# A change to a kernel

A Trainium2 kernel in Tile for eight cores. Each change is traced through the code before it is run; then its result is given, and at the end why.

## The inputs

From the reference program:

~~~python
D_MODEL = 2048
BATCH = 1
SEQ = 256
DEPTH = 1
N_META = 16
HEAD_DIM = 128
FOX_HEADS = 8
SB_HEADS = 8
FOX_WIDTH = FOX_HEADS * HEAD_DIM
SB_WIDTH = SB_HEADS * HEAD_DIM
D_FF = 5632
Q_BLOCK = 128
RMS_EPS = 1e-6
FFN_RESIDUAL_WEIGHT = 0.5
FORGET_BIAS_INIT = 3.0
IN_SIZES = [FOX_WIDTH, FOX_WIDTH, FOX_WIDTH, FOX_HEADS,
            SB_WIDTH, SB_WIDTH, SB_WIDTH,
            D_MODEL, D_MODEL]
IN_PROJ_WIDTH = sum(IN_SIZES)
IN_SPLIT_POINTS = [int(v) for v in np.cumsum(IN_SIZES)[:-1]]
kernel_name = "hybrid_fox_stickbreak_macaron"
_drawn_inputs = setup_float32
def setup_float32(seed: int = 0) -> dict:
    key = jax.random.key(0)
    ks = jax.random.split(key, 20)
    f32 = jnp.float32
    nrm = lambda k, shape, fan_in: jax.random.normal(k, shape, f32) * (fan_in ** -0.5)
    gain = lambda k, shape: 1.0 + 0.02 * jax.random.normal(k, shape, f32)
    return {
        "x": jax.random.normal(ks[0], (BATCH, SEQ, D_MODEL), f32),
        "meta_tokens": jax.random.normal(ks[1], (N_META, D_MODEL), f32),
        "ffn1_norm": gain(ks[2], (DEPTH, D_MODEL)),
        "ffn1_w_gate": nrm(ks[3], (DEPTH, D_MODEL, D_FF), D_MODEL),
        "ffn1_w_up": nrm(ks[4], (DEPTH, D_MODEL, D_FF), D_MODEL),
        "ffn1_w_down": nrm(ks[5], (DEPTH, D_FF, D_MODEL), D_FF),
        "mix_norm": gain(ks[6], (DEPTH, D_MODEL)),
        "w_in": nrm(ks[7], (DEPTH, D_MODEL, IN_PROJ_WIDTH), D_MODEL),
        "b_forget": FORGET_BIAS_INIT + 0.1 * jax.random.normal(ks[8], (DEPTH, FOX_HEADS), f32),
        "fox_q_norm": gain(ks[9], (DEPTH, FOX_HEADS, HEAD_DIM)),
        "fox_k_norm": gain(ks[10], (DEPTH, FOX_HEADS, HEAD_DIM)),
        "w_branch_fox": nrm(ks[11], (DEPTH, FOX_WIDTH, D_MODEL), FOX_WIDTH),
        "w_branch_sb": nrm(ks[12], (DEPTH, SB_WIDTH, D_MODEL), SB_WIDTH),
        "w_out": nrm(ks[13], (DEPTH, D_MODEL, D_MODEL), D_MODEL),
        "ffn2_norm": gain(ks[14], (DEPTH, D_MODEL)),
        "ffn2_w_gate": nrm(ks[15], (DEPTH, D_MODEL, D_FF), D_MODEL),
        "ffn2_w_up": nrm(ks[16], (DEPTH, D_MODEL, D_FF), D_MODEL),
        "ffn2_w_down": nrm(ks[17], (DEPTH, D_FF, D_MODEL), D_FF),
    }
def setup_float32(seed=0):
    import zlib
    import numpy as np
    out = dict(_drawn_inputs(seed))
    spreads = {}
    factors = {'ffn1_norm': 6.221,
     'mix_norm': 5.869,
     'b_forget': 19.374,
     'fox_q_norm': 8.0,
     'fox_k_norm': 8.0,
     'ffn2_norm': 7.493}
    for name, (base, spread) in spreads.items():
        noise = np.random.default_rng([zlib.crc32(name.encode()), seed]).standard_normal(out[name].shape)
        drawn = base * np.exp(spread * noise) if base else spread * noise
        out[name] = __import__('jax').numpy.asarray(drawn.astype(out[name].dtype))
    for name, factor in factors.items():
        out[name] = (out[name] * factor).astype(out[name].dtype)
    return out
def setup_inputs():
    return {k: jnp.asarray(v).astype(jnp.bfloat16) for k, v in setup_float32(0).items()}
~~~

## The kernel

This version passes the check below.

~~~python
import numpy as np
import concourse.bass as bass
import concourse.tile as tile
from concourse import mybir
BF = mybir.dt.bfloat16
F32 = mybir.dt.float32
I32 = mybir.dt.int32
ACT = mybir.ActivationFunctionType
OP = mybir.AluOpType
AX = mybir.AxisListType
ALL = ("core_a", "core_b", "hbm")
EPS = 1e-6
L = 272
NEG = -1.0e30
SCALE = 128 ** -0.5
def input_shard_spec():
    d2 = (None, None, ALL)
    d1 = (None, ALL)
    return {
        "ffn1_w_gate": d2, "ffn1_w_up": d2, "ffn1_w_down": d2,
        "ffn2_w_gate": d2, "ffn2_w_up": d2, "ffn2_w_down": d2,
        "w_branch_fox": d2, "w_branch_sb": d2, "w_out": d2,
        "mix_norm": d1, "ffn2_norm": d1,
    }
def kernel(tc, ins, outs):
    nc = tc.nc
    pid = nc.sync.partition_id()
    pidg = nc.gpsimd.partition_id()
    kinds = np.zeros((8, 128, 6), np.float32)
    kinds[:4, :, 0] = 1.0
    kinds[4:, :, 1] = 1.0
    kinds[:4, :, 2] = 1.0 / 128
    kinds[:4, :, 3] = EPS
    kinds[4:, :, 3] = 1.0
    kinds[:, :, 4:6] = kinds[:, :, 2:4] * 128
    kinds = nc.inline_tensor(kinds, name="head_kind")
    with tc.sbuf_pool(name="sb", bufs=1) as sp, tc.psum_pool(name="ps", bufs=8) as pp:
        shared = {}
        def sh(name, shape):
            shared[name] = sp.tile(shape, BF, name=name)
            return shared[name]
        ha = sh("ha", [128, 8, 2 * L])
        hb = sh("hb", [128, 8, 2 * L])
        hc = sh("hc", [128, 8, L])
        hd = sh("hd", [128, 4, L])
        hA = sh("hA", [128, 8, L])
        hB = sh("hB", [128, 8, L])
        oA = sh("oA", [128, 8, 256])
        oB = sh("oB", [128, 8, 256])
        xg = sh("xg", [128, 16, L])
        pr1 = sp.tile([128, 8, 5], F32, name="pr1")
        pr2 = sp.tile([128, 8, 2], F32, name="pr2")
        aps = [t[:] for t in shared.values()] + [pr1[:], pr2[:]]
        with tc.collective(replica_groups=[list(range(8))], shared_outs=aps, sems=24) as cc:
            with tc.manual_schedule():
                body(tc, nc, ins, outs, sp, pp, cc, pid, pidg, kinds, shared, pr1, pr2)
def body(tc, nc, ins, outs, sp, pp, cc, pid, pidg, kinds, S, pr1, pr2):
    V, A, P, G = nc.vector, nc.scalar, nc.tensor, nc.gpsimd
    ha, hb, hc, hd, hA, hB, oA, oB, xg = (S[n] for n in ("ha", "hb", "hc", "hd", "hA", "hB", "oA", "oB", "xg"))
    sems = list(cc.sems)
    def t(shape, dt, name, tag=None, bufs=None):
        kw = {}
        if tag:
            kw["tag"] = tag
        if bufs:
            kw["bufs"] = bufs
        return sp.tile(shape, dt, name=name, **kw)
    cnt = [0]
    def bank(dt=F32):
        cnt[0] += 1
        return pp.tile([128, 512 if dt == F32 else 1024], dt, name=f"pb{cnt[0]}", tag="bank")
    loads = []
    todo = []
    def after(i, gate):
        tc.add_manual_dep(i.ins, gate.ins.name, mybir.DependencyInfo(mybir.DependencyClass.Sync, mybir.DependencyReason.DATA), reason="send before this load")
    def pump(n, gate=None):
        for _ in range(min(n, len(todo))):
            i = load(*todo.pop(0))
            if gate is not None:
                after(i, gate)
                gate = None
    def later(dst, src):
        todo.append((dst, src))
    def load(dst, src, depth=4):
        i = nc.sync.dma_start(out=dst, in_=src)
        if len(loads) >= depth:
            tc.add_manual_dep(i.ins, loads[-depth].ins.name,
                              mybir.DependencyInfo(mybir.DependencyClass.Sync, mybir.DependencyReason.DATA),
                              reason="bound the loads in flight")
        loads.append(i)
        return i
    def bcast(dst, src, pat, sizes=None):
        s = sems.pop(0)
        kw = {"sizes": sizes} if sizes else {}
        inc = cc.remote_dma_broadcast_einops(dst, src, remote_sem=s, repeat=pat, **kw)
        return lambda: cc.wait_inc(s, inc, acquire=[dst])
    x = ins["x"]
    xv = x[0, :, :].rearrange("(t p) f -> p t f", p=128)
    xt = t([128, 2, 2048], BF, "xt", "x8")
    xm = t([32, 2048], BF, "xm", "w4")
    nc.scalar.dma_start(out=xm[0:16, :], in_=ins["meta_tokens"][:, :])
    nc.scalar.dma_start(out=xm[16:17, :], in_=ins["ffn1_norm"][:, :])
    w1 = []
    XC = ((0, 2), (2, 4), (4, 8), (8, 12), (12, 16))
    for c in range(4):
        w = t([128, 4, 2, 256], BF, f"ffn1w1{c}", f"w1{c}")
        for k0, k1 in XC:
            if k0 // 4 != c:
                continue
            nc.sync.dma_start(out=xt[:, :, k0 * 128:k1 * 128], in_=xv[:, :, k0 * 128:k1 * 128])
            for s, nm in enumerate(("ffn1_w_gate", "ffn1_w_up")):
                q = nc.scalar if k1 <= 4 else nc.sync
                q.dma_start(out=w[:, k0 - 4 * c:k1 - 4 * c, s, :], in_=ins[nm][0, k0 * 128:k1 * 128, 0:256].rearrange("(k p) n -> p k n", p=128))
        w1.append([w[:, k, :, :] for k in range(4)])
    w1 = [k for c in w1 for k in c]
    warm = t([128, 512], BF, "warm", "pT0")
    V.memset(warm[:], 0.0)
    ident = t([128, 128], BF, "ident")
    identf = t([128, 128], F32, "identf")
    onesb = t([128, 128], BF, "onesb")
    mfox = t([128, 128], BF, "mfox", "snd0")
    msb = t([128, 128], BF, "msb", "snd1")
    mask = t([128, 128], BF, "mask")
    tri = t([128, L], BF, "tri")
    kd = t([128, 6], F32, "kd")
    for idt in (ident, identf):
        G.memset(idt[:], 0.0)
        G.affine_select(out=idt[:], in_=idt[:], compare_op=OP.not_equal, fill=1.0, base=0, pattern=[[-1, 128]], channel_multiplier=1)
    V.memset(onesb[:], 1.0)
    G.memset(mfox[:], 0.0)
    G.affine_select(out=mfox[:], in_=mfox[:], compare_op=OP.is_ge, fill=NEG, base=0, pattern=[[-1, 128]], channel_multiplier=1)
    G.memset(msb[:], 0.0)
    G.affine_select(out=msb[:], in_=msb[:], compare_op=OP.is_gt, fill=NEG, base=0, pattern=[[-1, 128]], channel_multiplier=1)
    def gu1_load(p, load=load):
        w1 = []
        for c in range(2):
            w = t([128, 8, 2, 256], BF, f"{p}w1{c}", f"wqk{c}")
            for h in range(2):
                for s, nm in enumerate((f"{p}_w_gate", f"{p}_w_up")):
                    r0 = c * 1024 + h * 512
                    load(w[:, 4 * h:4 * h + 4, s, :], ins[nm][0, r0:r0 + 512, 0:256].rearrange("(k p) n -> p k n", p=128))
            w1 += [w[:, k, :, :] for k in range(8)]
        return w1
    def gu2_load(p, load=load):
        w2 = []
        for c in range(4):
            w = t([128, 4, 960], BF, f"{p}w2{c}", f"w2{c}")
            for h in range(2):
                for s, nm in enumerate((f"{p}_w_gate", f"{p}_w_up")):
                    r0 = c * 512 + h * 256
                    load(w[:, 2 * h:2 * h + 2, s * 512:s * 512 + 448], ins[nm][0, r0:r0 + 256, 256:704].rearrange("(k p) n -> p k n", p=128))
            w2.append(w)
        return w2
    def pair_up(w2):
        for w in w2:
            V.tensor_copy(w[:, :, 448:512], w[:, :, 896:960])
    G.memset(tri[:], 1.0)
    G.affine_select(out=tri[:], in_=tri[:], compare_op=OP.is_ge, fill=0.0, base=0, pattern=[[1, L]], channel_multiplier=-1)
    def rest_load(p, d):
        wr = ins[f"{p}_w_down"][0, :, :].rearrange("(r q) n -> r q n", q=704)
        for r in range(8):
            G.dma_start(out=d[r * 16:(r + 1) * 16, :, :], in_=wr[r, 640:704, :].rearrange("(c p) n -> p c n", p=16))
    def down_load(p, load=load):
        w = ins[f"{p}_w_down"][0, :, :].rearrange("(r q) n -> q r n", q=704)
        tiles = []
        for j in range(5):
            d = t([128, 8, 256], BF, f"{p}wd{j}", f"wd{j}")
            for h in range(2):
                load(d[:, 4 * h:4 * h + 4, :], w[j * 128:(j + 1) * 128, 4 * h:4 * h + 4, :])
            tiles.append(d)
        d = t([128, 4, 256], BF, f"{p}wdr", "wdr")
        tiles.append(d)
        return tiles
    wi = ins["w_in"][0, :, :].rearrange("(r m p) n -> p m r n", m=2, p=128)
    xo = t([128, 2, 256], BF, "xo")
    xmo = t([16, 256], BF, "xmo")
    wf = t([128, 2, 8, 2], BF, "wf")
    small = t([128, 10], BF, "small")
    h0 = (pidg % 4) * 2
    G.dma_start(out=xo[:], in_=xv[:, :, bass.ds(pidg * 256, 256)])
    G.dma_start(out=xmo[:], in_=ins["meta_tokens"][:, bass.ds(pidg * 256, 256)])
    G.dma_start(out=small[:, 0:2], in_=ins["mix_norm"][:, :].rearrange("a (m p) -> (a p) m", p=128))
    G.dma_start(out=small[:, 2:4], in_=ins["ffn2_norm"][:, :].rearrange("a (m p) -> (a p) m", p=128))
    G.dma_start(out=kd[:], in_=kinds[bass.ds(pidg, 1), :, :].rearrange("a p c -> (a p) c"))
    G.dma_start(out=small[:, 4:6], in_=ins["fox_q_norm"][0, bass.ds(h0, 2), :].rearrange("a p -> p a"))
    G.dma_start(out=small[:, 6:8], in_=ins["fox_k_norm"][0, bass.ds(h0, 2), :].rearrange("a p -> p a"))
    G.dma_start(out=small[:, 8:10], in_=ins["b_forget"][:, bass.ds(h0, 2)].broadcast_to([128, 2]))
    w2 = gu2_load("ffn1")
    pw = bank()
    for _ in range(7):
        P.matmul(pw[:], lhsT=warm[:, 0:128], rhs=warm[:], start=True, stop=True)
    pm = bank(BF)
    for k in range(16):
        P.transpose(pm[:, 18 * k:18 * k + 17], xm[0:17, k * 128:(k + 1) * 128], ident[0:17, 0:17])
    pmv = pm[:, 0:288].rearrange("p (k c) -> p k c", c=18)
    S1 = t([128, 4], F32, "S1")
    V.memset(S1[:], 1.0)
    A.activation(oB[0:16, :, :].rearrange("p r f -> p (r f)"), xm[0:16, :], ACT.Square, accum_out=S1[0:16, 2:3])
    g1 = t([128, 16], F32, "g1")
    V.tensor_copy(g1[:], pmv[:, :, 16])
    V.tensor_tensor(xg[:, :, 0:16], pmv[:, :, 0:16], g1[:].rearrange("p (k a) -> p k a", a=1).broadcast_to([128, 16, 16]), op=OP.mult)
    S1c = t([128, 2, 5], F32, "S1c")
    junk = oA[:].rearrange("p r f -> p (r f)")
    def xpose(q):
        k0, k1 = XC[q]
        px = [bank(BF), bank(BF)]
        for k in range(k1 - k0):
            for tt in range(2):
                P.transpose(px[k % 2][:, k // 2 * 256 + tt * 128:k // 2 * 256 + tt * 128 + 128], xt[:, tt, (k0 + k) * 128:(k0 + k + 1) * 128], ident[:])
        for k in range(k1 - k0):
            kk = k0 + k
            src = px[k % 2][:, k // 2 * 256:k // 2 * 256 + 256]
            if k % 2 == 0:
                V.tensor_scalar(xg[:, kk, 16:L], src, g1[:, kk:kk + 1], None, op0=OP.mult)
            else:
                A.activation(xg[:, kk, 16:L], src, ACT.Copy, scale=g1[:, kk:kk + 1])
    def xsquare(q):
        k0, k1 = XC[q]
        for tt in range(2):
            A.activation(junk[:, 0:(k1 - k0) * 128], xt[:, tt, k0 * 128:k1 * 128], ACT.Square, accum_out=S1c[:, tt, q:q + 1])
    def rsqrt(dst, src, n, name, pre=None, fill=()):
        xe = t([128, n], F32, name + "xe", "nrxe%d" % n)
        ti = t([128, n], I32, name + "ti", "nrti%d" % n)
        t1 = t([128, n], F32, name + "t1", "nrt1%d" % n)
        if pre is not None:
            V.tensor_scalar(xe[:], src, pre, EPS, op0=OP.mult, op1=OP.add)
            src = xe[:]
        V.tensor_scalar(ti[:], src.bitcast(I32), 1, None, op0=OP.logical_shift_right)
        V.tensor_scalar(dst.bitcast(I32), ti[:], -1.0, float(0x5F3759DF), op0=OP.mult, op1=OP.add)
        for i in range(2):
            if i < len(fill):
                fill[i]()
            V.tensor_tensor(t1[:], dst, dst, op=OP.mult)
            V.scalar_tensor_tensor(t1[:], t1[:], -0.5, src, op0=OP.mult, op1=OP.mult)
            V.scalar_tensor_tensor(dst, t1[:], 1.5, dst, op0=OP.add, op1=OP.mult)
        return src
    def diags(r, cols, name, tag="diag", parts=1):
        out = []
        for i, (c, off, n) in enumerate(cols):
            ds = [t([128, n], BF, f"{name}d{i}{q}", f"{tag}{i}{q}") for q in range(parts)]
            V.tensor_scalar(ds[0][:], ident[:, 0:n], r[:, c:c + 1], None, op0=OP.mult)
            if parts == 2:
                V.scalar_tensor_tensor(ds[1][:], ident[:, 0:n], r[:, c:c + 1], ds[0][:], op0=OP.mult, op1=OP.subtract)
            out.append((ds, off, n))
        return out
    def spread_mm(dst, ds):
        for q, d in enumerate(ds):
            P.matmul(dst, lhsT=onesb[:], rhs=d[:], start=q == 0, stop=q == len(ds) - 1)
    def spread(ds, name, width, places=None, tag="rb", bufs=2):
        ps = None if places else bank()
        rb = t([128, width], F32, name, tag, bufs=bufs)
        for i, (d, off, n) in enumerate(ds):
            dst = places[i][:, 0:n] if places else ps[:, off:off + n]
            spread_mm(dst, d)
            if places:
                A.copy(rb[:, off:off + n], dst)
        if not places:
            A.copy(rb[:], ps[:, 0:width])
        return rb
    own = [t([128, 2, L], BF, "own0"), t([128, 2, L], BF, "own1"), t([128, L], BF, "own2"), t([64, L], BF, "own3")]
    def glu(dst, pg, pu, rbg, rbu, np_, n, name):
        tg = t([128, L], F32, name + "tg", "tg", bufs=2)
        vu = t([128, L], F32, name + "vu", "vu", bufs=2)
        V.tensor_tensor(tg[0:np_, 0:n], pg, rbg, op=OP.mult)
        A.activation(tg[0:np_, 0:n], tg[0:np_, 0:n], ACT.Silu)
        V.tensor_tensor(vu[0:np_, 0:n], pu, rbu, op=OP.mult)
        V.tensor_tensor(dst, tg[0:np_, 0:n], vu[0:np_, 0:n], op=OP.mult)
    def ffn_gu(p, w1, w2, wd, pass1, rhs, n, get_rb):
        b1 = [bank() for _ in range(4)]
        def step1(k, off, wd, ap):
            for j in range(2):
                for s in range(2):
                    P.matmul(b1[2 * j + s][:, off:off + wd], lhsT=w1[k][:, s, j * 128:(j + 1) * 128], rhs=ap, start=k == 0, stop=k == 15)
        pass1(step1)
        b2 = [bank() for _ in range(4)]
        rb = None
        b3 = None
        lag = 6 if p == "ffn1" else 16
        at = 1 if p == "ffn1" else 5
        def step3(k):
            for i, c in ((2, 384), (0, 256), (1, 768)):
                P.matmul(b3[i][:, 0:n], lhsT=w2[k // 4][:, k % 4, c:c + 128], rhs=rhs(k), start=k == 0, stop=k == 15)
        for k in range(16):
            for j in range(2):
                for s in range(2):
                    P.matmul(b2[2 * j + s][:, 0:n], lhsT=w2[k // 4][:, k % 4, s * 512 + j * 128:s * 512 + (j + 1) * 128], rhs=rhs(k), start=k == 0, stop=k == 15)
            if k == at:
                rb = get_rb([b[:, 272:512] for b in b1])
                for j in range(2):
                    glu(own[0][:, j, 0:n], b1[2 * j][:, 0:n], b1[2 * j + 1][:, 0:n], rb[:, 0:n], rb[:, 0:n], 128, n, f"{p}a{j}")
                if lag < 16:
                    pair_up(w2)
            if k >= lag:
                if b3 is None:
                    b3 = [bank() for _ in range(3)]
                step3(k - lag)
        if p == "ffn2":
            rest_load(p, wd[5])
        w_a = bcast(ha[:, :, 0:2 * n].rearrange("p r (j f) -> p r j f", j=2), own[0][:, :, 0:n], "R p j f -> S p R j f")
        if lag == 16:
            pair_up(w2)
        for j in range(2):
            glu(own[1][:, j, 0:n], b2[2 * j][:, 0:n], b2[2 * j + 1][:, 0:n], rb[:, 0:n], rb[:, 0:n], 128, n, f"{p}b{j}")
        w_b = bcast(hb[:, :, 0:2 * n].rearrange("p r (j f) -> p r j f", j=2), own[1][:, :, 0:n], "R p j f -> S p R j f")
        w_a()
        if lag < 16:
            for k in range(16 - lag, 16):
                step3(k)
        else:
            b3 = [bank() for _ in range(3)]
            for k in range(16):
                P.matmul(b3[2][:, 0:n], lhsT=w2[k // 4][:, k % 4, 384:512], rhs=rhs(k), start=k == 0, stop=k == 15)
        glu(own[3][:, 0:n], b3[2][0:64, 0:n], b3[2][64:128, 0:n], rb[0:64, 0:n], rb[64:128, 0:n], 64, n, f"{p}d")
        w_d = bcast(hd[:, :, 0:n], own[3][:, 0:n], "R (c p) f -> S (R p) c f", {"p": 16})
        if lag == 16:
            for i in range(2):
                for k in range(16):
                    P.matmul(b3[i][:, 0:n], lhsT=w2[k // 4][:, k % 4, 256 + 512 * i:384 + 512 * i], rhs=rhs(k), start=k == 0, stop=k == 15)
        w_b()
        glu(own[2][:, 0:n], b3[0][:, 0:n], b3[1][:, 0:n], rb[:, 0:n], rb[:, 0:n], 128, n, f"{p}c")
        w_c = bcast(hc[:, :, 0:n], own[2][:, 0:n], "R p f -> S p R f")
        w_d()
        w_c()
    def hid_tiles(n):
        out = []
        for h, base in ((ha, 0), (hb, 2)):
            for j in range(2):
                for r in range(8):
                    out.append((base + j, r, h[:, r, j * n:(j + 1) * n]))
        for c in range(4):
            out.append((5, c, hd[:, c, 0:n]))
        for r in range(8):
            out.append((4, r, hc[:, r, 0:n]))
        return out
    r1 = t([128, 4], F32, "r1")
    d1 = []
    def ffn1_pass1(step):
        xpose(0)
        xsquare(0)
        for q, (k0, k1) in enumerate(XC):
            for k in range(k0, k1):
                step(k, 0, L, xg[:, k, :])
                if k == (k0 + k1) // 2 - 1 and q < 4:
                    xpose(q + 1)
                    xsquare(q + 1)
        V.tensor_reduce(S1[:, 0:2], S1c[:], axis=AX.X, op=OP.add)
        rsqrt(r1[:, 0:3], S1[:, 0:3], 3, "n1", pre=1.0 / 2048)
        d1.extend(diags(r1, [(0, 16, 128), (1, 144, 128), (2, 0, 16)], "rb1", parts=2))
    wd1 = down_load("ffn1")
    rest_load("ffn1", wd1[5])
    ffn_gu("ffn1", w1, w2, wd1, ffn1_pass1, lambda k: xg[:, k, :], L, lambda pl: spread(d1, "rb1", L, pl))
    sm = t([128, 10], F32, "sm")
    V.tensor_copy(sm[:], small[:])
    gq = t([128, 8], F32, "gq")
    V.tensor_scalar(gq[:, 0:4], sm[:, 0:4], 0.5, None, op0=OP.mult)
    V.tensor_tensor(gq[:, 4:6], sm[:, 4:6], sm[:, 6:8], op=OP.mult)
    V.tensor_scalar(gq[:, 4:6], gq[:, 4:6], kd[:, 0:1], kd[:, 1:2], op0=OP.mult, op1=OP.add)
    V.tensor_scalar(mask[:], mfox[:], kd[:, 0:1], None, op0=OP.mult)
    V.scalar_tensor_tensor(mask[:], msb[:], kd[:, 1:2], mask[:], op0=OP.mult, op1=OP.add)
    V.tensor_scalar(gq[:, 6:7], kd[:, 0:1], NEG, None, op0=OP.mult)
    pr = bank(BF)
    for m in range(2):
        P.transpose(pr[:, m * 272:m * 272 + 16], xmo[:, m * 128:(m + 1) * 128], ident[0:16, 0:16])
        for tt in range(2):
            P.transpose(pr[:, m * 272 + 16 + tt * 128:m * 272 + 144 + tt * 128], xo[:, tt, m * 128:(m + 1) * 128], ident[:])
    xres = t([128, 2, L], F32, "xres", "xres")
    xresg = t([128, 2, L], F32, "xresg", "hg")
    for m in range(2):
        A.copy(xres[:, m, :], pr[:, m * 272:(m + 1) * 272])
        A.activation(xresg[:, m, :], pr[:, m * 272:(m + 1) * 272], ACT.Copy, scale=sm[:, m:m + 1])
    wqk = [t([128, 8, 3, 256], BF, f"wqk{m}", f"wqk{m}") for m in range(2)]
    wgt = [[t([128, 8, 256], BF, f"wgt{m}{i}", f"w1{2 * m + i}") for i in range(2)] for m in range(2)]
    for m in range(2):
        load(wf[:, m, :, :], wi[:, m, :, bass.ds(pid * 2 + 3072, 2)])
    col0 = pid * 256 + (pid // 4) * 2056
    for m in range(2):
        for i in (1, 0, 2):
            for h in range(2):
                load(wqk[m][:, 4 * h:4 * h + 4, i, :], wi[:, m, 4 * h:4 * h + 4, bass.ds(col0 + 1024 * i, 256)])
    for i, o in enumerate((6152, 8200)):
        for m in range(2):
            for h in range(2):
                load(wgt[m][i][:, 4 * h:4 * h + 4, :], wi[:, m, 4 * h:4 * h + 4, bass.ds(pid * 256 + o, 256)])
    wbr = [t([128, 8, 256], BF, f"wbr{i}", ("w4", "w4b")[i]) for i in range(2)]
    for i, nm in enumerate(("w_branch_fox", "w_branch_sb")):
        v = ins[nm][0, :, :].rearrange("(r p) n -> p r n", p=128)
        for h in range(2):
            load(wbr[i][:, 4 * h:4 * h + 4, :], v[:, 4 * h:4 * h + 4, :])
    wo = t([128, 16, 256], BF, "wo", "x8")
    for h in range(4):
        load(wo[:, 4 * h:4 * h + 4, :], ins["w_out"][0, h * 512:(h + 1) * 512, :].rearrange("(k p) n -> p k n", p=128))
    w1b = gu1_load("ffn2", later)
    w2b = gu2_load("ffn2", later)
    pump(10)
    hs = t([128, 2, L], BF, "hs")
    h1res = t([128, 2, L], F32, "h1res")
    sqh = t([128, 2, L], BF, "sqh", "sqh")
    HT = hid_tiles(L)
    w_h = []
    pds = [bank(), bank()]
    def down1(m, lo, hi):
        for i in range(lo, hi):
            wt, r, ap = HT[i]
            P.matmul(pds[m][:, 0:L], lhsT=wd1[wt][:, r, m * 128:(m + 1) * 128], rhs=ap, start=i == 0, stop=i == 43)
    down1(0, 0, 16)
    down1(1, 0, 16)
    down1(0, 16, 44)
    for m in range(2):
        pd = pds[m]
        if m == 1:
            down1(1, 16, 44)
        V.scalar_tensor_tensor(hs[:, m, :], pd[:, 0:L], gq[:, m:m + 1], xresg[:, m, :], op0=OP.mult, op1=OP.add)
        w_h.append(bcast((hA, hB)[m][:], hs[:, m, :], "R p f -> S p R f"))
        V.scalar_tensor_tensor(h1res[:, m, :], pd[:, 0:L], 0.5, xres[:, m, :], op0=OP.mult, op1=OP.add)
        A.activation(sqh[:, m, :], h1res[:, m, :], ACT.Square)
        if m == 1:
            w_h[0]()
    kt = [(0, 128), (128, 128), (256, 16)]
    QT = [(16, 144), (144, 272)]
    h1g = t([128, 2, L], F32, "h1g", "hg")
    bq = [bank() for _ in range(6)]
    pq = bank()
    sown = t([128, 5], F32, "sown")
    V.memset(sown[:], 256.0)
    TG = [(16, 128), (144, 128)] + kt
    HH = (hA, hB)
    def proj(m, i):
        for r in range(8):
            P.matmul(bq[i][:, 0:L], lhsT=wqk[m][:, r, i // 2, (i % 2) * 128:(i % 2) * 128 + 128], rhs=HH[m][:, r, :], start=m == 0 and r == 0, stop=m == 1 and r == 7)
    for n_, i in enumerate((2, 3, 0, 1, 4, 5)):
        proj(0, i)
        if n_ == 1:
            for c, (o, n) in enumerate(TG):
                for m in range(2):
                    P.matmul(pq[0:n, c:c + 1], lhsT=sqh[:, m, o:o + n], rhs=onesb[:, 0:1], start=m == 0, stop=m == 1)
            V.tensor_copy(sown[:, 0:4], pq[:, 0:4])
            V.tensor_copy(sown[0:16, 4:5], pq[0:16, 4:5])
            w_s = bcast(pr1[:], sown[:], "R p f -> S p R f")
            w_h[1]()
            w_s()
    for m in range(2):
        G.tensor_scalar(h1g[:, m, :], h1res[:, m, :], sm[:, 2 + m:3 + m], None, op0=OP.mult)
    ssum = t([128, 5], F32, "ssum")
    ms2 = t([128, 5], F32, "ms2")
    r2 = t([128, 5], F32, "r2")
    mse = t([128, 5], F32, "mse")
    V.tensor_reduce(ssum[:], pr1[:].rearrange("p r c -> p c r"), axis=AX.X, op=OP.add)
    V.tensor_scalar(ms2[:], ssum[:], 1.0 / 2048, EPS, op0=OP.mult, op1=OP.add)
    rsqrt(r2[:], ms2[:], 5, "n2")
    V.tensor_scalar(mse[:, 0:2], ms2[:, 0:2], kd[:, 5:6], None, op0=OP.mult)
    V.tensor_scalar(mse[:, 2:5], ms2[:, 2:5], kd[:, 3:4], None, op0=OP.mult)
    d2 = diags(r2, [(2, 0, 128), (3, 128, 128), (4, 256, 16)], "rb2", "diagc", 2)
    sqq = t([128, 4, L], BF, "sqq")
    qk = t([128, 4, L], BF, "qk")
    vT = t([128, 2, L], BF, "vT", "sqh")
    sfk = t([128, 6], F32, "sfk")
    sfq = t([128, 4], F32, "sfq")
    fk = t([128, 6], F32, "fk")
    fq = t([128, 4], F32, "fq")
    kraw = [t([128, L], F32, f"kraw{h}", f"Tb{h}") for h in range(2)]
    pfl = bank()
    fl = t([128, 3, 2], F32, "fl")
    spf = t([128, 3, 2], F32, "spf")
    sph = t([128, 2, 3, 2], BF, "sph")
    V.memset(sfk[:], 1.0)
    V.memset(fl[:], 0.0)
    def flogit(c):
        o, n = kt[c]
        for kk in range(16):
            m, r = kk // 8, kk % 8
            P.matmul(pfl[0:n, 2 * c:2 * c + 2], lhsT=HH[m][:, r, o:o + n], rhs=wf[:, m, r, :], start=kk == 0, stop=kk == 15)
    def post(i):
        A.activation(sqq[:, i, :], bq[i][:, 0:L], ACT.Square)
        if i < 2:
            A.activation(qk[:, i, :], bq[i][:, 0:L], ACT.Copy, scale=gq[:, 4 + i:5 + i])
        else:
            A.copy(kraw[i - 2][:], bq[i][:, 0:L])
    proj(1, 2)
    post(2)
    flogit(0)
    proj(1, 3)
    post(3)
    flogit(1)
    flogit(2)
    for h in range(2):
        for c, (o, n) in enumerate(kt):
            cc_ = 16 + 2 * h + c if c < 2 else 20 + h
            P.matmul(pq[0:n, cc_:cc_ + 1], lhsT=sqq[:, 2 + h, o:o + n], rhs=onesb[:, 0:1], start=True, stop=True)
    V.tensor_tensor(fl[:, 0:2, :], pfl[:, 0:4].rearrange("p (a b) -> p a b", a=2), r2[:, 2:4].rearrange("p (a b) -> p a b", b=1).broadcast_to([128, 2, 2]), op=OP.mult)
    V.tensor_scalar(fl[0:16, 2, :], pfl[0:16, 4:6], r2[0:16, 4:5], None, op0=OP.mult)
    V.tensor_tensor(fl[:], fl[:], sm[:, 8:10].rearrange("p (a b) -> p a b", a=1).broadcast_to([128, 3, 2]), op=OP.add)
    A.activation(spf[:], fl[:], ACT.Softplus, scale=-1.0)
    for h in range(2):
        V.scalar_tensor_tensor(sfk[:, 2 * h:2 * h + 2], pq[:, 16 + 2 * h:18 + 2 * h], kd[:, 2:3], mse[:, 2:4], op0=OP.mult, op1=OP.add)
    V.scalar_tensor_tensor(sfk[0:16, 4:6], pq[0:16, 20:22], kd[0:16, 2:3], mse[0:16, 4:5].broadcast_to([16, 2]), op0=OP.mult, op1=OP.add)
    proj(1, 0)
    post(0)
    G.tensor_scalar(spf[:], spf[:], kd[:, 0:1], None, op0=OP.mult)
    G.tensor_copy(sph[:, 0, :, :], spf[:])
    G.tensor_tensor(sph[:, 1, :, :], spf[:], sph[:, 0, :, :], op=OP.subtract)
    rsqrt(fk[:], sfk[:], 6, "n3")
    dk = []
    for h in range(2):
        dk.append(diags(fk, [(2 * h, 0, 128), (2 * h + 1, 128, 128), (4 + h, 256, 16)], f"fk{h}", ("diag", "diagb")[h]))
    proj(1, 1)
    post(1)
    D = []
    for h in range(2):
        pD = bank()
        n_ = 0
        for c, (o, n) in enumerate(kt):
            for part in range(2):
                P.matmul(pD[:, o:L], lhsT=sph[:, part, c, h:h + 1].broadcast_to([128, 128]), rhs=tri[:, 0:L - o], start=n_ == 0, stop=n_ == 5)
                n_ += 1
        D.append(t([128, L], F32, f"D{h}"))
        A.copy(D[h][:], pD[:, 0:L])
    for h in range(2):
        for c, (o, n) in enumerate(QT):
            P.matmul(pq[:, 32 + 2 * h + c:33 + 2 * h + c], lhsT=sqq[:, h, o:o + 128], rhs=onesb[:, 0:1], start=True, stop=True)
    pks = []
    for h in range(2):
        pk = bank()
        for d, off, n in dk[h]:
            spread_mm(pk[:, off:off + n], d)
        pks.append(pk)
    for h in range(2):
        V.scalar_tensor_tensor(sfq[:, 2 * h:2 * h + 2], pq[:, 32 + 2 * h:34 + 2 * h], kd[:, 4:5], mse[:, 0:2], op0=OP.mult, op1=OP.add)
    def kscale(h):
        return lambda: V.tensor_tensor(qk[:, 2 + h, :], kraw[h][:], pks[h][:, 0:L], op=OP.mult)
    rsqrt(fq[:], sfq[:], 4, "n5", fill=(kscale(0), kscale(1)))
    proj(1, 4)
    A.copy(vT[:, 0, :], bq[4][:, 0:L])
    sig = [t([128, 2, 2, 128], F32, f"sig{i}", ("tgt", "sgb")[i]) for i in range(2)]
    pg = [None, None]
    def gate_mm(half, i, m2, parts=(0, 1)):
        if pg[half] is None:
            pg[half] = bank()
        c = 2 * i + m2
        o = QT[half][0]
        for kk in range(8 * parts[0], 8 * parts[-1] + 8):
            m, r = kk // 8, kk % 8
            P.matmul(pg[half][:, c * 128:(c + 1) * 128], lhsT=wgt[m][i][:, r, m2 * 128:(m2 + 1) * 128], rhs=HH[m][:, r, o:o + 128], start=kk == 0, stop=kk == 15)
    def gate_out(half):
        o = QT[half][0]
        i_ = V.tensor_tensor(sig[half][:].rearrange("p a b c -> p (a b) c"), pg[half][:].rearrange("p (a c) -> p a c", a=4), rb2[:, o:o + 128].rearrange("p (a c) -> p a c", a=1).broadcast_to([128, 4, 128]), op=OP.mult)
        A.activation(sig[half][:], sig[half][:], ACT.Tanh, scale=0.5)
        return i_
    Vt = [t([128, 3, 128], BF, f"V{i}") for i in range(2)]
    pvb = []
    def vtrans(h):
        pv = bank(BF)
        for j, (o, n) in enumerate(kt):
            P.transpose(pv[0:n, j * 128:(j + 1) * 128], vT[:, h, o:o + n], ident[:])
        pvb.append(pv)
    def vscale(h):
        for j, (o, n) in enumerate(kt):
            A.activation(Vt[h][0:n, j, :], pvb[h][0:n, j * 128:(j + 1) * 128], ACT.Copy, scale=r2[0:n, 2 + j:3 + j])
    pl = []
    zo = (0, 144)
    for h in range(2):
        b = bank()
        for i, (o, nk) in enumerate(QT):
            c = zo[i]
            P.matmul(b[:, c:c + nk], lhsT=qk[:, h, o:o + 128], rhs=qk[:, 2 + h, 0:nk], start=True, stop=False)
            P.matmul(b[:, c + o:c + o + 128], lhsT=ident[:], rhs=mask[:], start=False, stop=True)
        pl.append(b)
    proj(1, 5)
    A.copy(vT[:, 1, :], bq[5][:, 0:L])
    T = [[t([128, L], F32, f"T{i}{h}", (("tg", "vu")[h] if i == 0 else f"Tb{h}"), bufs=2 if i == 0 else 1) for h in range(2)] for i in range(2)]
    sp_ = [[t([128, L], F32, f"sp{i}{h}", f"sp{i}{h}") for h in range(2)] for i in range(2)]
    e_ = [[t([128, L], BF, f"e{i}{h}", f"e{i}{h}") for h in range(2)] for i in range(2)]
    mx = t([128, 4], F32, "mx")
    su = t([128, 4], F32, "su")
    def logits(i, h):
        o, nk = QT[i]
        V.scalar_tensor_tensor(T[i][h][:, 0:nk], pl[h][:, zo[i]:zo[i] + nk], fq[:, 2 * h + i:2 * h + i + 1], D[h][:, 0:nk], op0=OP.mult, op1=OP.add)
        A.activation(sp_[i][h][:, 0:nk], T[i][h][:, 0:nk], ACT.Softplus, scale=kd[:, 1:2], bias=gq[:, 6:7])
    def rowmax(i):
        nk = QT[i][1]
        for h in range(2):
            V.tensor_reduce(mx[:, 2 * i + h:2 * i + h + 1], T[i][h][:, 0:nk], axis=AX.X, op=OP.max)
        V.tensor_scalar(mx[:, 2 * i:2 * i + 2], mx[:, 2 * i:2 * i + 2], kd[:, 0:1], None, op0=OP.mult)
    def weights(i):
        nk = QT[i][1]
        for h in range(2):
            r_ = sp_[i][h][:, 0:nk][:, ::-1]
            V.tensor_tensor_scan(r_, r_, r_, mx[:, 2 * i + h:2 * i + h + 1], op0=OP.add, op1=OP.bypass)
            if i == 1 and h == 0:
                normalize(0)
                etrans(0)
        for h in range(2):
            V.tensor_tensor(T[i][h][:, 0:nk], T[i][h][:, 0:nk], sp_[i][h][:, 0:nk], op=OP.subtract)
            A.activation(e_[i][h][:, 0:nk], T[i][h][:, 0:nk], ACT.Exp, accum_out=su[:, 2 * i + h:2 * i + h + 1])
    def normalize(i):
        nk = QT[i][1]
        s = su[:, 2 * i:2 * i + 2]
        V.tensor_scalar(s, s, kd[:, 0:1], kd[:, 1:2], op0=OP.mult, op1=OP.add)
        V.reciprocal(s, s)
        for h in range(2):
            V.tensor_scalar(e_[i][h][:, 0:nk], e_[i][h][:, 0:nk], su[:, 2 * i + h:2 * i + h + 1], None, op0=OP.mult)
    w_o = []
    sent = []
    pT = [t([128, 2, 3, 128], BF, f"pT{i}", f"pT{i}") for i in range(2)]
    def key_tiles(i):
        nk = QT[i][1]
        return [(a, min(n, nk - a)) for a, n in kt if a < nk]
    def etrans(i):
        kts = key_tiles(i)
        nf = len(kts) - 1
        for h in range(2):
            pt = bank(BF)
            for j, (a, n) in enumerate(kts):
                P.transpose(pt[0:n, j * 128:(j + 1) * 128], e_[i][h][:, a:a + n], ident[:])
            cp = A.copy if (i == 0 or h == 1) else V.tensor_copy
            ptv = pt[:, 0:384].rearrange("p (j c) -> p j c", j=3)
            cp(pT[i][:, h, 0:nf, :], ptv[:, 0:nf, :])
            cp(pT[i][0:16, h, nf, :], ptv[0:16, nf, :])
    def attend(i):
        po = bank()
        os_ = t([128, 2, 128], BF, f"os{i}", f"snd{i}")
        kts = key_tiles(i)
        for h in range(2):
            for j, (a, n) in enumerate(kts):
                P.matmul(po[:, h * 128:(h + 1) * 128], lhsT=Vt[h][0:n, a // 128, :], rhs=pT[i][0:n, h, j, :], start=j == 0, stop=j == len(kts) - 1)
        sent.append(A.copy(os_[:], po[:, 0:256].rearrange("p (a b) -> p a b", a=2)))
        w_o.append(bcast((oA, oB)[i][:].rearrange("p r (a b) -> p r a b", a=2), os_[:], "R p a b -> S p R a b"))
    for i in range(2):
        for h in range(2):
            logits(i, h)
    gate_mm(0, 0, 0)
    rowmax(0)
    weights(0)
    vtrans(0)
    vtrans(1)
    rb2 = spread(d2, "rb2", L)
    vscale(0)
    vscale(1)
    gate_mm(0, 0, 1)
    gate_mm(0, 1, 0)
    rowmax(1)
    weights(1)
    gate_mm(0, 1, 1, (0,))
    attend(0)
    normalize(1)
    gate_mm(0, 1, 1, (1,))
    gate_mm(1, 0, 0)
    etrans(1)
    gate_mm(1, 0, 1)
    attend(1)
    gate_out(0)
    pump(3, sent[1])
    w_o[0]()
    w_o[1]()
    mg = [ha[:, :, 0:256], hb[:, :, 0:256]]
    waits = []
    for i in range(2):
        pb = [bank(), bank()]
        o = (oA, oB)[i]
        ms_ = t([128, 2, 128], BF, f"ms{i}", f"snd{i}")
        ta = t([128, 2, 128], F32, f"ta{i}", "sp00")
        tb = t([128, 2, 128], F32, f"tb{i}", "sp01")
        if i == 1:
            gate_mm(1, 1, 0)
            gate_mm(1, 1, 1)
            pump(2, gate_out(1))
        for m in range(2):
            for s in range(2):
                for kk in range(8):
                    r, j = 4 * s + kk // 2, kk % 2
                    P.matmul(pb[s][:, m * 128:(m + 1) * 128], lhsT=wbr[s][:, kk, m * 128:(m + 1) * 128], rhs=o[:, r, j * 128:(j + 1) * 128], start=kk == 0, stop=kk == 7)
        for m in range(2):
            c = slice(m * 128, (m + 1) * 128)
            V.scalar_tensor_tensor(ta[:, m, :], sig[i][:, 0, m, :], 1.0, pb[0][:, c], op0=OP.add, op1=OP.mult)
            V.scalar_tensor_tensor(tb[:, m, :], sig[i][:, 1, m, :], 1.0, pb[1][:, c], op0=OP.add, op1=OP.mult)
            add_ = V.tensor_tensor(ms_[:, m, :], ta[:, m, :], tb[:, m, :], op=OP.add)
            waits.append(bcast(mg[i][:, :, c], ms_[:, m, :], "R p b -> S p R b"))
    pump(1, add_)
    for w in waits:
        w()
    h2res = t([128, 2, 256], F32, "h2res", "tgt")
    xgf = xg[:].rearrange("p a b -> p (a b)")
    h2 = [xgf[:, i * 2048:(i + 1) * 2048].rearrange("p (r j f) -> p r j f", r=8, j=2) for i in range(2)]
    h2both = xgf[:, 0:4096].rearrange("p (h r j f) -> p r j h f", h=2, r=8, j=2)
    sqh2 = t([128, 2, 256], BF, "sqh2", "sqh")
    waits = []
    for i in range(2):
        po = bank()
        for m in range(2):
            for q in range(16):
                r, j = q % 8, q // 8
                kk = 2 * r + j
                P.matmul(po[:, m * 128:(m + 1) * 128], lhsT=wo[:, kk, m * 128:(m + 1) * 128], rhs=mg[i][:, r, j * 128:(j + 1) * 128], start=q == 0, stop=q == 15)
        h2s = t([128, 2, 128], BF, f"h2s{i}", f"snd{i}")
        c0 = 16 + i * 128
        for m in range(2):
            V.scalar_tensor_tensor(h2s[:, m, :], po[:, m * 128:(m + 1) * 128], gq[:, 2 + m:3 + m], h1g[:, m, c0:c0 + 128], op0=OP.mult, op1=OP.add)
        waits.append(bcast(h2[i], h2s[:], "R p j f -> S p R j f"))
        i_ = V.scalar_tensor_tensor(h2res[:, :, i * 128:(i + 1) * 128], po[:, 0:256].rearrange("p (a b) -> p a b", a=2), 0.5, h1res[:, :, c0:c0 + 128], op0=OP.mult, op1=OP.add)
        A.activation(sqh2[:, :, i * 128:(i + 1) * 128], h2res[:, :, i * 128:(i + 1) * 128], ACT.Square)
        if i == 1:
            wd2 = down_load("ffn2", later)
        pump((2, 99)[i], i_)
    for w in waits:
        w()
    def ffn2_pass1(step):
        for k in range(16):
            step(k, 0, 128, h2[0][:, k // 2, k % 2, :])
            if k == 10:
                pq = bank()
                for i in range(2):
                    for m in range(2):
                        P.matmul(pq[:, i:i + 1], lhsT=sqh2[:, m, i * 128:(i + 1) * 128], rhs=onesb[:, 0:1], start=m == 0, stop=m == 1)
                sown2 = t([128, 2], F32, "sown2")
                V.tensor_copy(sown2[:], pq[:, 0:2])
                bcast(pr2[:], sown2[:], "R p f -> S p R f")()
        for k in range(16):
            step(k, 128, 128, h2[1][:, k // 2, k % 2, :])
        s3 = t([128, 2], F32, "s3")
        V.tensor_reduce(s3[:], pr2[:].rearrange("p r c -> p c r"), axis=AX.X, op=OP.add)
        r3 = t([128, 2], F32, "r3")
        rsqrt(r3[:], s3[:], 2, "n4", pre=1.0 / 2048)
        d4.extend(diags(r3, [(0, 0, 128), (1, 128, 128)], "rb3", parts=2))
    d4 = []
    ffn_gu("ffn2", w1b, w2b, wd2, ffn2_pass1, lambda k: h2both[:, k // 2, k % 2, :, :], 256, lambda pl: spread(d4, "rb3", 256, pl))
    res = t([128, 2, 256], F32, "res", "xres")
    for i in range(2):
        pr_ = bank()
        for m in range(2):
            P.transpose(pr_[:, m * 128:(m + 1) * 128], h2res[:, m, i * 128:(i + 1) * 128], identf[:])
        A.copy(res[:, i, :], pr_[:, 0:256])
    HT = hid_tiles(256)
    out = outs[0]
    parts = ((0, 0, 256, oA), (1, 0, 128, oB), (1, 128, 128, hA))
    for n_, (i, c0, cn, rt) in enumerate(parts):
        pd = bank()
        for q, (wt, r, ap) in enumerate(HT):
            P.matmul(pd[:, 0:cn], lhsT=ap[:, i * 128:(i + 1) * 128], rhs=wd2[wt][:, r, c0:c0 + cn], start=q == 0, stop=q == 43)
        fo = t([128, 256], BF, f"fo{n_}", ("snd0", "snd1", "e00")[n_])
        V.scalar_tensor_tensor(fo[:, 0:cn], pd[:, 0:cn], 0.5, res[:, i, c0:c0 + cn], op0=OP.mult, op1=OP.add)
        fin = rt[:, :, 0:cn]
        bcast(fin, fo[:, 0:cn], "R p f -> S p R f")()
        nc.sync.dma_start(out=out[0, i * 128:(i + 1) * 128, :].rearrange("p (r f) -> p r f", r=8)[:, :, c0:c0 + cn], in_=fin)
~~~

## The check

Each version is built for the chip and then run in the instruction-level simulator with its race detector on. The run must end, and the outputs must be finite and agree with the reference within bounds. A version can fail by a data race, a semaphore race, a deadlock, NaN or inf, wrong values, a read of memory that it has not written, or a refusal by the build. The simulator fills memory that was never written with NaN and refuses most reads of bytes that still belong to an earlier tile. Tile gives a tile its slot at its first write; tiles of one tag take their slots in the order in which the code first writes them, while other ready work may be reordered; a deadlock over slots is found when the kernel is built.

## Change 1, to the kernel above

~~~diff
--- before.py
+++ after.py
@@ -98,25 +98,21 @@
     xv = x[0, :, :].rearrange("(t p) f -> p t f", p=128)
     xt = t([128, 2, 2048], BF, "xt", "x8")
     xm = t([32, 2048], BF, "xm", "w4")
-    nc.scalar.dma_start(out=xm[0:16, :], in_=ins["meta_tokens"][:, :])
+    nc.sync.dma_start(out=xm[0:16, :], in_=ins["meta_tokens"][:, :])
     nc.scalar.dma_start(out=xm[16:17, :], in_=ins["ffn1_norm"][:, :])
     w1 = []
-    XC = ((0, 2), (2, 4), (4, 8), (8, 12), (12, 16))
     for c in range(4):
+        nc.sync.dma_start(out=xt[:, :, c * 512:(c + 1) * 512], in_=xv[:, :, c * 512:(c + 1) * 512])
         w = t([128, 4, 2, 256], BF, f"ffn1w1{c}", f"w1{c}")
-        for k0, k1 in XC:
-            if k0 // 4 != c:
-                continue
-            nc.sync.dma_start(out=xt[:, :, k0 * 128:k1 * 128], in_=xv[:, :, k0 * 128:k1 * 128])
-            for s, nm in enumerate(("ffn1_w_gate", "ffn1_w_up")):
-                q = nc.scalar if k1 <= 4 else nc.sync
-                q.dma_start(out=w[:, k0 - 4 * c:k1 - 4 * c, s, :], in_=ins[nm][0, k0 * 128:k1 * 128, 0:256].rearrange("(k p) n -> p k n", p=128))
+        for s, nm in enumerate(("ffn1_w_gate", "ffn1_w_up")):
+            nc.sync.dma_start(out=w[:, :, s, :], in_=ins[nm][0, c * 512:(c + 1) * 512, 0:256].rearrange("(k p) n -> p k n", p=128))
         w1.append([w[:, k, :, :] for k in range(4)])
     w1 = [k for c in w1 for k in c]
     warm = t([128, 512], BF, "warm", "pT0")
     V.memset(warm[:], 0.0)
     ident = t([128, 128], BF, "ident")
     identf = t([128, 128], F32, "identf")
+    onesf = t([128, 128], F32, "onesf")
     onesb = t([128, 128], BF, "onesb")
     mfox = t([128, 128], BF, "mfox", "snd0")
     msb = t([128, 128], BF, "msb", "snd1")
@@ -126,6 +122,7 @@
     for idt in (ident, identf):
         G.memset(idt[:], 0.0)
         G.affine_select(out=idt[:], in_=idt[:], compare_op=OP.not_equal, fill=1.0, base=0, pattern=[[-1, 128]], channel_multiplier=1)
+    V.memset(onesf[:], 1.0)
     V.memset(onesb[:], 1.0)
     G.memset(mfox[:], 0.0)
     G.affine_select(out=mfox[:], in_=mfox[:], compare_op=OP.is_ge, fill=NEG, base=0, pattern=[[-1, 128]], channel_multiplier=1)
@@ -199,25 +196,23 @@
     g1 = t([128, 16], F32, "g1")
     V.tensor_copy(g1[:], pmv[:, :, 16])
     V.tensor_tensor(xg[:, :, 0:16], pmv[:, :, 0:16], g1[:].rearrange("p (k a) -> p k a", a=1).broadcast_to([128, 16, 16]), op=OP.mult)
-    S1c = t([128, 2, 5], F32, "S1c")
+    S1c = t([128, 2, 4], F32, "S1c")
     junk = oA[:].rearrange("p r f -> p (r f)")
     def xpose(q):
-        k0, k1 = XC[q]
         px = [bank(BF), bank(BF)]
-        for k in range(k1 - k0):
+        for k in range(4):
             for tt in range(2):
-                P.transpose(px[k % 2][:, k // 2 * 256 + tt * 128:k // 2 * 256 + tt * 128 + 128], xt[:, tt, (k0 + k) * 128:(k0 + k + 1) * 128], ident[:])
-        for k in range(k1 - k0):
-            kk = k0 + k
+                P.transpose(px[k % 2][:, k // 2 * 256 + tt * 128:k // 2 * 256 + tt * 128 + 128], xt[:, tt, (q * 4 + k) * 128:(q * 4 + k + 1) * 128], ident[:])
+        for k in range(4):
+            kk = q * 4 + k
             src = px[k % 2][:, k // 2 * 256:k // 2 * 256 + 256]
             if k % 2 == 0:
                 V.tensor_scalar(xg[:, kk, 16:L], src, g1[:, kk:kk + 1], None, op0=OP.mult)
             else:
                 A.activation(xg[:, kk, 16:L], src, ACT.Copy, scale=g1[:, kk:kk + 1])
     def xsquare(q):
-        k0, k1 = XC[q]
         for tt in range(2):
-            A.activation(junk[:, 0:(k1 - k0) * 128], xt[:, tt, k0 * 128:k1 * 128], ACT.Square, accum_out=S1c[:, tt, q:q + 1])
+            A.activation(junk[:, 0:512], xt[:, tt, q * 512:(q + 1) * 512], ACT.Square, accum_out=S1c[:, tt, q:q + 1])
     def rsqrt(dst, src, n, name, pre=None, fill=()):
         xe = t([128, n], F32, name + "xe", "nrxe%d" % n)
         ti = t([128, n], I32, name + "ti", "nrti%d" % n)
@@ -237,15 +232,15 @@
     def diags(r, cols, name, tag="diag", parts=1):
         out = []
         for i, (c, off, n) in enumerate(cols):
-            ds = [t([128, n], BF, f"{name}d{i}{q}", f"{tag}{i}{q}") for q in range(parts)]
-            V.tensor_scalar(ds[0][:], ident[:, 0:n], r[:, c:c + 1], None, op0=OP.mult)
+            ds = [t([128, n], F32 if parts == 1 else BF, f"{name}d{i}{q}", f"{tag}{i}{q}") for q in range(parts)]
+            V.tensor_scalar(ds[0][:], (identf if parts == 1 else ident)[:, 0:n], r[:, c:c + 1], None, op0=OP.mult)
             if parts == 2:
                 V.scalar_tensor_tensor(ds[1][:], ident[:, 0:n], r[:, c:c + 1], ds[0][:], op0=OP.mult, op1=OP.subtract)
             out.append((ds, off, n))
         return out
     def spread_mm(dst, ds):
         for q, d in enumerate(ds):
-            P.matmul(dst, lhsT=onesb[:], rhs=d[:], start=q == 0, stop=q == len(ds) - 1)
+            P.matmul(dst, lhsT=(onesf if len(ds) == 1 else onesb)[:], rhs=d[:], start=q == 0, stop=q == len(ds) - 1)
     def spread(ds, name, width, places=None, tag="rb", bufs=2):
         ps = None if places else bank()
         rb = t([128, width], F32, name, tag, bufs=bufs)
@@ -258,13 +253,18 @@
             A.copy(rb[:], ps[:, 0:width])
         return rb
     own = [t([128, 2, L], BF, "own0"), t([128, 2, L], BF, "own1"), t([128, L], BF, "own2"), t([64, L], BF, "own3")]
-    def glu(dst, pg, pu, rbg, rbu, np_, n, name):
-        tg = t([128, L], F32, name + "tg", "tg", bufs=2)
-        vu = t([128, L], F32, name + "vu", "vu", bufs=2)
-        V.tensor_tensor(tg[0:np_, 0:n], pg, rbg, op=OP.mult)
-        A.activation(tg[0:np_, 0:n], tg[0:np_, 0:n], ACT.Silu)
-        V.tensor_tensor(vu[0:np_, 0:n], pu, rbu, op=OP.mult)
-        V.tensor_tensor(dst, tg[0:np_, 0:n], vu[0:np_, 0:n], op=OP.mult)
+    def glu(jobs, rb, n, name):
+        tiles = []
+        for i, (dst, pg, pu, np_, u0) in enumerate(jobs):
+            tg = t([128, L], F32, f"{name}tg{i}", "tg", bufs=2)
+            vu = t([128, L], F32, f"{name}vu{i}", "vu", bufs=2)
+            V.tensor_tensor(tg[0:np_, 0:n], pg, rb[0:np_, 0:n], op=OP.mult)
+            A.activation(tg[0:np_, 0:n], tg[0:np_, 0:n], ACT.Silu)
+            V.tensor_tensor(vu[0:np_, 0:n], pu, rb[u0:u0 + np_, 0:n], op=OP.mult)
+            tiles.append((dst, tg, vu, np_))
+        for dst, tg, vu, np_ in tiles:
+            last = V.tensor_tensor(dst, tg[0:np_, 0:n], vu[0:np_, 0:n], op=OP.mult)
+        return last
     def ffn_gu(p, w1, w2, wd, pass1, rhs, n, get_rb):
         b1 = [bank() for _ in range(4)]
         def step1(k, off, wd, ap):
@@ -275,8 +275,8 @@
         b2 = [bank() for _ in range(4)]
         rb = None
         b3 = None
-        lag = 6 if p == "ffn1" else 16
-        at = 1 if p == "ffn1" else 5
+        lag = 8 if p == "ffn1" else 16
+        at = 4 if p == "ffn1" else 5
         def step3(k):
             for i, c in ((2, 384), (0, 256), (1, 768)):
                 P.matmul(b3[i][:, 0:n], lhsT=w2[k // 4][:, k % 4, c:c + 128], rhs=rhs(k), start=k == 0, stop=k == 15)
@@ -286,8 +286,7 @@
                     P.matmul(b2[2 * j + s][:, 0:n], lhsT=w2[k // 4][:, k % 4, s * 512 + j * 128:s * 512 + (j + 1) * 128], rhs=rhs(k), start=k == 0, stop=k == 15)
             if k == at:
                 rb = get_rb([b[:, 272:512] for b in b1])
-                for j in range(2):
-                    glu(own[0][:, j, 0:n], b1[2 * j][:, 0:n], b1[2 * j + 1][:, 0:n], rb[:, 0:n], rb[:, 0:n], 128, n, f"{p}a{j}")
+                glu([(own[0][:, j, 0:n], b1[2 * j][:, 0:n], b1[2 * j + 1][:, 0:n], 128, 0) for j in range(2)], rb, n, p + "a")
                 if lag < 16:
                     pair_up(w2)
             if k >= lag:
@@ -299,8 +298,7 @@
         w_a = bcast(ha[:, :, 0:2 * n].rearrange("p r (j f) -> p r j f", j=2), own[0][:, :, 0:n], "R p j f -> S p R j f")
         if lag == 16:
             pair_up(w2)
-        for j in range(2):
-            glu(own[1][:, j, 0:n], b2[2 * j][:, 0:n], b2[2 * j + 1][:, 0:n], rb[:, 0:n], rb[:, 0:n], 128, n, f"{p}b{j}")
+        glu([(own[1][:, j, 0:n], b2[2 * j][:, 0:n], b2[2 * j + 1][:, 0:n], 128, 0) for j in range(2)], rb, n, p + "b")
         w_b = bcast(hb[:, :, 0:2 * n].rearrange("p r (j f) -> p r j f", j=2), own[1][:, :, 0:n], "R p j f -> S p R j f")
         w_a()
         if lag < 16:
@@ -310,17 +308,18 @@
             b3 = [bank() for _ in range(3)]
             for k in range(16):
                 P.matmul(b3[2][:, 0:n], lhsT=w2[k // 4][:, k % 4, 384:512], rhs=rhs(k), start=k == 0, stop=k == 15)
-        glu(own[3][:, 0:n], b3[2][0:64, 0:n], b3[2][64:128, 0:n], rb[0:64, 0:n], rb[64:128, 0:n], 64, n, f"{p}d")
+        glu([(own[3][:, 0:n], b3[2][0:64, 0:n], b3[2][64:128, 0:n], 64, 64)], rb, n, p + "d")
         w_d = bcast(hd[:, :, 0:n], own[3][:, 0:n], "R (c p) f -> S (R p) c f", {"p": 16})
         if lag == 16:
             for i in range(2):
                 for k in range(16):
                     P.matmul(b3[i][:, 0:n], lhsT=w2[k // 4][:, k % 4, 256 + 512 * i:384 + 512 * i], rhs=rhs(k), start=k == 0, stop=k == 15)
         w_b()
-        glu(own[2][:, 0:n], b3[0][:, 0:n], b3[1][:, 0:n], rb[:, 0:n], rb[:, 0:n], 128, n, f"{p}c")
+        last = glu([(own[2][:, 0:n], b3[0][:, 0:n], b3[1][:, 0:n], 128, 0)], rb, n, p + "c")
         w_c = bcast(hc[:, :, 0:n], own[2][:, 0:n], "R p f -> S p R f")
         w_d()
         w_c()
+        return last
     def hid_tiles(n):
         out = []
         for h, base in ((ha, 0), (hb, 2)):
@@ -337,18 +336,18 @@
     def ffn1_pass1(step):
         xpose(0)
         xsquare(0)
-        for q, (k0, k1) in enumerate(XC):
-            for k in range(k0, k1):
-                step(k, 0, L, xg[:, k, :])
-                if k == (k0 + k1) // 2 - 1 and q < 4:
+        for q in range(4):
+            for k in range(4):
+                step(q * 4 + k, 0, L, xg[:, q * 4 + k, :])
+                if k == 1 and q < 3:
                     xpose(q + 1)
                     xsquare(q + 1)
         V.tensor_reduce(S1[:, 0:2], S1c[:], axis=AX.X, op=OP.add)
         rsqrt(r1[:, 0:3], S1[:, 0:3], 3, "n1", pre=1.0 / 2048)
-        d1.extend(diags(r1, [(0, 16, 128), (1, 144, 128), (2, 0, 16)], "rb1", parts=2))
+        d1.extend(diags(r1, [(0, 16, 128), (1, 144, 128), (2, 0, 16)], "rb1"))
     wd1 = down_load("ffn1")
     rest_load("ffn1", wd1[5])
-    ffn_gu("ffn1", w1, w2, wd1, ffn1_pass1, lambda k: xg[:, k, :], L, lambda pl: spread(d1, "rb1", L, pl))
+    hid_last = ffn_gu("ffn1", w1, w2, wd1, ffn1_pass1, lambda k: xg[:, k, :], L, lambda pl: spread(d1, "rb1", L, pl))
     sm = t([128, 10], F32, "sm")
     V.tensor_copy(sm[:], small[:])
     gq = t([128, 8], F32, "gq")
@@ -371,7 +370,9 @@
     wqk = [t([128, 8, 3, 256], BF, f"wqk{m}", f"wqk{m}") for m in range(2)]
     wgt = [[t([128, 8, 256], BF, f"wgt{m}{i}", f"w1{2 * m + i}") for i in range(2)] for m in range(2)]
     for m in range(2):
-        load(wf[:, m, :, :], wi[:, m, :, bass.ds(pid * 2 + 3072, 2)])
+        i_ = load(wf[:, m, :, :], wi[:, m, :, bass.ds(pid * 2 + 3072, 2)])
+        if m == 0:
+            after(i_, hid_last)
     col0 = pid * 256 + (pid // 4) * 2056
     for m in range(2):
         for i in (1, 0, 2):
@@ -425,8 +426,9 @@
     TG = [(16, 128), (144, 128)] + kt
     HH = (hA, hB)
     def proj(m, i):
+        lo = 16 if i < 2 else 0
         for r in range(8):
-            P.matmul(bq[i][:, 0:L], lhsT=wqk[m][:, r, i // 2, (i % 2) * 128:(i % 2) * 128 + 128], rhs=HH[m][:, r, :], start=m == 0 and r == 0, stop=m == 1 and r == 7)
+            P.matmul(bq[i][:, lo:L], lhsT=wqk[m][:, r, i // 2, (i % 2) * 128:(i % 2) * 128 + 128], rhs=HH[m][:, r, lo:L], start=m == 0 and r == 0, stop=m == 1 and r == 7)
     for n_, i in enumerate((2, 3, 0, 1, 4, 5)):
         proj(0, i)
         if n_ == 1:
@@ -470,9 +472,10 @@
             m, r = kk // 8, kk % 8
             P.matmul(pfl[0:n, 2 * c:2 * c + 2], lhsT=HH[m][:, r, o:o + n], rhs=wf[:, m, r, :], start=kk == 0, stop=kk == 15)
     def post(i):
-        A.activation(sqq[:, i, :], bq[i][:, 0:L], ACT.Square)
+        lo = 16 if i < 2 else 0
+        A.activation(sqq[:, i, lo:L], bq[i][:, lo:L], ACT.Square)
         if i < 2:
-            A.activation(qk[:, i, :], bq[i][:, 0:L], ACT.Copy, scale=gq[:, 4 + i:5 + i])
+            A.activation(qk[:, i, lo:L], bq[i][:, lo:L], ACT.Copy, scale=gq[:, 4 + i:5 + i])
         else:
             A.copy(kraw[i - 2][:], bq[i][:, 0:L])
     proj(1, 2)
~~~

### Trace

1. The hunks, in order.
 - `xm` meta rows move to the sync queue. `XC` is removed; the x and `w1{c}` loads become four 512-wide chunks, all on sync.
 - New `onesf` [128,128] F32, written by `V.memset`.
 - `S1c` shrinks to [128,2,4]; `xpose` and `xsquare` run 4 columns of k per q.
 - `diags` with parts 1 gives F32 tiles from `identf`; `spread_mm` picks `onesf` for a single part.
 - `glu` takes a job list, tags "tg" and "vu" (bufs 2), and returns the last multiply.
 - `lag` 6 to 8, `at` 1 to 4 for ffn1.
 - rb1 diagonals become one F32 part instead of two BF.
 - The first `wf` load waits on `hid_last`.
 - `proj` and `post` skip columns 0..15 for i<2.

2. Input loads. c=0 writes `xt[:, :, 0:512]`, c=3 writes 1536:2048, so all 2048 columns are covered. `w[:, :, s, :]` for s=0,1 fills [128,4,2,256] from rows c*512..c*512+511, giving k 0..3. `w1` still flattens to 16 entries. The two `xm` DMAs write rows 0..15 and row 16, disjoint, and the transposes read `xm[0:17]`. Different queues give no order between them, and none is needed between disjoint rows. Is a leftover use of `XC` possible? `xpose`, `xsquare` and `ffn1_pass1` are all rewritten, and no other printed line names it.

3. Pass 1. `xpose(0)` runs before `step(0)`. At q=0, k=1 it calls `xpose(1)`, at q=2, k=1 `xpose(3)`; q=3 calls none. Step indices run 0..15, start at 0 and stop at 15. In a px bank the last write ends at 1*256+128+128=512 of 1024 elements. `xg[:, kk, 16:L]` is written for kk 0..15 and columns 0..15 by the earlier `tensor_tensor`. `S1c` columns 0..3 are written for both tt before the `tensor_reduce`; no fifth, unwritten column is left. `junk[:, 0:512]` fits in 2048.

4. PSUM banks in ffn1. First writes: pw, pm, two px, four b1 is eight. `xpose(1)` takes banks of pw and pm, whose uses were traced earlier, and later px reuse released px banks. b2 takes four more. At k=4 `get_rb` writes `b[:, 272:512]` of b1. Does `start=True` there damage the b1 sums? As the Trainium skill says of PSUM, the first matmul of a group clears written-bits over the bank, not data; b1 had its stop at k=15 of pass 1, so columns 0..271 are intact. `glu` then reads b1 in the same trip, freeing the banks before b3 is first written at k=8. No cycle: nothing b1's release needs lies behind step3.

5. Lag. k=8..15 give `step3(0..7)`, then `range(8, 16)` gives 8..15. `pair_up` is called at k=4, before `step3(0)` reads columns 384:512, which include the copied 448:512. Columns 512..767 read by b2 are not what it alters.

6. `glu`. For two jobs V runs tg0, vu0, tg1, vu1, mul0, mul1. Can the two live tiles starve a slot? Tags "tg" and "vu" have two slots each; the next call's first write waits only for mul0 and mul1, earlier in V's order. For the 64-row job u0=64, so `pu` at 64:128 pairs with `rb[64:128]` as before, and the output lands in rows 0:64. Operands are the same pairs, one from PSUM.

7. F32 diagonals. `identf` has its writer in the `ident, identf` loop, `onesf` its memset. rb1: len(ds)=1, so lhsT and rhs are both F32; fk0 and fk1 likewise. d2 and d4 pass parts 2, so they pair BF with `onesb`. No mixed-dtype matmul arises. Values are only more exact than one BF part. Tag "diag00" holds F32 then, for rb3, BF; the slot takes the maximum.

8. Space, in bytes per partition, each tile padded to 32. Shared and pr: 49760. x8, w4, w4b, w1*: 32768, giving 82528. pT: 3072, 85600. ident, identf, onesf, onesb, snd, mask, tri, kd: 3392, 88992. wqk 24576, w2 30720, wd and wdr 22528: 166816. xo, xmo, wf, small 1632; own 3264; tg, vu, rb 6528: 178240. xres, hg, hs, h1res, sqh 8704; sqq, qk 4352; Tb, D 4352; tgt, sgb 4096; V 1536; sp 4352; e 2176: 207808. Diagonals: diag 512+512+64+256+256=1600, diagb 1088, diagc 1088, so 3776: 211584. Small tiles, counting even the never-written `xe` ones: 1280, so 212864. The skill's SBUF page gives 224 less 16 KiB, about 208 KiB, which is 212992. It fits by 128 bytes. The old kernel was 1536 lower (onesf 512, diagonals 1056, less 32 for `S1c`). A builder reservation beyond the descriptor scratch is not shown.

9. `after(i_, hid_last)`. Does a sync-queue load held for the last ffn1 multiply block something that multiply needs? Its inputs come from w2, `xg` and rb; the loads of x, w2 and the first five wd1 tiles stand earlier on sync. The multiply also follows `w_b()`, whose sends are traced before the new load. The gate points backward in code order, as in `pump`, so no cycle forms on any core.

10. Skipped columns. `proj(m, 0)` writes `bq[0][:, 16:272]`; `post(0)` reads 16:272 and fills `sqq` and `qk` there. Readers with h<2: `sqq[:, h, o:o+128]` and `qk[:, h, o:o+128]` with o=16 and 144, ending at 272. Nothing reads 0:16 of those rows. The key tiles, i=2,3, and v keep lo=0, and their readers from 0 are served.

11. Weighing. Values, ordering, slots and banks all close. The riskiest new access is the F32 pair `onesf` and `ds[0]`, closed by `V.memset(onesf[:], 1.0)` and the parts test in both helpers. The remaining exposure is a build refusal for space, where the sum leaves 128 bytes. The forecast is that the version should pass.

Verdict before the run: it passes the check (chance of passing: 81 in 100).

### Result

The version was refused by the build.

~~~text
ValueError: Not enough space for pool "sb" with 207.875 kb per partition, max_allocated=0 in MemoryType.SB. There was 207.8740234375 kb per partition left
Pool allocated at kernel.py:42
~~~

## Trying a fix

The message says that pool "sb" needs 207.875 kb per partition, which is 212864 bytes, while 207.8740234375 kb, or 212863 bytes, is left: one byte too few. Step 8 adds up the same 212864, but sets it against 212992. The change added 1536 bytes net: `onesf` 512, the F32 diagonals 1056, less 32 for `S1c`; the kernel before it took 211328. At least one padded unit of 32 bytes has to go. `rsqrt` makes `xe` at every call, although only calls with `pre` write or read it. The calls for n2, n3 and n5 pass none, so tags "nrxe5", "nrxe6" and "nrxe4" hold 32 unused bytes each. Making `xe` inside the `pre` branch frees 96 bytes and keeps every new F32 tile; narrowing a diagonal would undo part of the change.

~~~diff
--- before.py
+++ after.py
@@ -215,8 +215,8 @@
             A.activation(junk[:, 0:512], xt[:, tt, q * 512:(q + 1) * 512], ACT.Square, accum_out=S1c[:, tt, q:q + 1])
     def rsqrt(dst, src, n, name, pre=None, fill=()):
-        xe = t([128, n], F32, name + "xe", "nrxe%d" % n)
         ti = t([128, n], I32, name + "ti", "nrti%d" % n)
         t1 = t([128, n], F32, name + "t1", "nrt1%d" % n)
         if pre is not None:
+            xe = t([128, n], F32, name + "xe", "nrxe%d" % n)
             V.tensor_scalar(xe[:], src, pre, EPS, op0=OP.mult, op1=OP.add)
             src = xe[:]
~~~

The pool falls to 212768 bytes against 212863 left, so 95 remain. The recount matches the message's 207.875 kb only with the unwritten tiles in it, so dropping three of them should count. Calls n1 and n4 still make `xe` before use, and no value or order changes. The remaining risk is a slot, bank or race fault that the refusal hid; the trace's order of slots and banks speaks against one. Chance of passing: 85 in 100.

The patched version passed the check.

The run confirms that the patched version builds and passes the whole check, so no second fault lay behind the refusal; it was not run on a chip. The patch cures the fault for the check: the pool really asks for less. It adds no order and gives up no part of the change. No message prints the new total, so 212768 and the 95 bytes left rest on the recount.

## Why change 1 failed

The rule that decides is the build's: a pool must fit, as the sum of its padded slots, in the bytes left per partition, and a tag takes its slot even when its tile is never written. Before the change the margin was 1535 bytes, kept by the all-BF diagonals and the absence of `onesf`; the change asked for 1536.

On a chip. The build refuses this version, so no program exists and nothing reaches a chip.

The trace in hindsight. Step 8 went wrong at "It fits by 128 bytes." Its addition was right, the three unwritten `xe` tiles included. The limit was not: the SBUF page says about 208 KiB usable, and the step took that rounded figure as exactly 212992, which is 129 bytes more than was left. The step even noted that a further builder reservation was not shown.

Step 11 named the space as the remaining exposure, yet forecast a pass on a margin that an approximate limit cannot settle. The exact limit is printed only in the build's message. Step 8 had also named tiles that hold space and are never written, which is what the patched version frees. Steps 2 to 6, 9 and 10 do not bear on this refusal, and the passing run of the patched version agrees with their conclusions.

To carry over. When a change adds a tile or makes one larger in a nearly full pool, add up the padded bytes of each tag's largest tile, times its `bufs`, and treat a margin of some hundred bytes against the skill's ≈208 KiB as undecided. Count tiles that are made and never written, and look among them first for space to give back.
